# A change to a kernel

A Trainium2 kernel in Tile for eight cores. Each change is traced through the code before it is run; then its result is given, and at the end why.

## The inputs

From the reference program:

~~~python
D_MODEL = 1024
BATCH = 1
SEQ = 512
DEPTH = 1
CHUNK = 64
CONV_WIDTH = D_MODEL
CONV_K = 31
LRU_WIDTH = D_MODEL
LRU_HEADS = 8
LRU_HEAD_DIM = LRU_WIDTH // LRU_HEADS
LRU_CONV_K = 4
LRU_C = 8.0
N_BRANCH = 2
N_EXPERTS = 32
TOP_K = 4
D_EXPERT = D_MODEL
SWIGLU_LIMIT = 7.0
SWIGLU_ALPHA = 1.702
MOE_BLOCK = 128
LN_EPS = 1e-5
DEEPNORM_ALPHA = (2.0 * DEPTH) ** 0.25
DEEPNORM_BETA = (8.0 * DEPTH) ** -0.25
IN_COLS = 2 * CONV_WIDTH + 2 * LRU_WIDTH + N_BRANCH * D_MODEL
kernel_name = 'hybrid_conv_rglru_moe_block'
_first_inputs = setup_float32
~~~

The reference program's inputs, by name, type and shape, before any split over the cores:

~~~text
x: bfloat16 [1, 512, 1024]
c: bfloat16 [1, 1024]
w_ada: bfloat16 [1, 1024, 6144]
b_ada: bfloat16 [1, 6144]
w_in: bfloat16 [1, 1024, 6144]
b_in: bfloat16 [1, 6144]
w_cv_dw: bfloat16 [1, 31, 1024]
b_cv_dw: bfloat16 [1, 1024]
ln_cv_g: bfloat16 [1, 1024]
ln_cv_b: bfloat16 [1, 1024]
w_cv_out: bfloat16 [1, 1024, 1024]
w_lru_conv: bfloat16 [1, 4, 1024]
b_lru_conv: bfloat16 [1, 1024]
w_lru_a: bfloat16 [1, 8, 128, 128]
b_lru_a: bfloat16 [1, 1024]
w_lru_x: bfloat16 [1, 8, 128, 128]
b_lru_x: bfloat16 [1, 1024]
lru_lambda: bfloat16 [1, 1024]
w_lru_out: bfloat16 [1, 1024, 1024]
w_o: bfloat16 [1, 1024, 1024]
b_o: bfloat16 [1, 1024]
ln1_g: bfloat16 [1, 1024]
ln1_b: bfloat16 [1, 1024]
w_router: bfloat16 [1, 1024, 32]
b_router: bfloat16 [1, 32]
w_up: bfloat16 [1, 32, 1024, 2048]
b_up: bfloat16 [1, 32, 2048]
w_down: bfloat16 [1, 32, 1024, 1024]
b_down: bfloat16 [1, 32, 1024]
ln2_g: bfloat16 [1, 1024]
ln2_b: bfloat16 [1, 1024]
~~~

## The kernel

This version passes the check below.

~~~python
import concourse.bass as bass
from concourse import mybir
from concourse.masks import make_identity
BF = mybir.dt.bfloat16
F32 = mybir.dt.float32
I32 = mybir.dt.int32
ALU = mybir.AluOpType
ACT = mybir.ActivationFunctionType
AX = ("core_a", "core_b", "hbm")
RG = [list(range(8))]
ET = mybir.EngineType
ALPHA = 2.0 ** 0.25
EPS = 1e-5
KB = 1024
def input_shard_spec():
    return {
        "x": (None, AX, None),
        "w_ada": (None, None, AX),
        "b_ada": (None, AX),
        "w_cv_dw": (None, None, AX),
        "b_cv_dw": (None, AX),
        "w_lru_conv": (None, None, AX),
        "b_lru_conv": (None, AX),
        "b_lru_a": (None, AX),
        "b_lru_x": (None, AX),
        "lru_lambda": (None, AX),
        "w_lru_a": (None, AX, None, None),
        "w_lru_x": (None, AX, None, None),
        "w_up": (None, ("core_a", "core_b"), None, "hbm"),
        "b_up": (None, ("core_a", "core_b"), "hbm"),
        "w_down": (None, ("core_a", "core_b"), "hbm", None),
    }
def dep(tc, later, earlier, sync=True):
    cls = mybir.DependencyClass.Sync if sync else mybir.DependencyClass.NoSync
    tc.add_manual_dep(later.ins, earlier.ins.name, mybir.DependencyInfo(cls, mybir.DependencyReason.DATA), reason="queue depth")
def kernel(tc, ins, outs):
    nc = tc.nc
    V, A, G, T, Y = nc.vector, nc.scalar, nc.gpsimd, nc.tensor, nc.sync
    out = outs[0]
    pid_s = nc.sync.partition_id()
    pid_v = nc.vector.partition_id()
    with tc.sbuf_pool(name="const", bufs=1) as cp, tc.sbuf_pool(name="big", bufs=1) as bp, \
            tc.psum_pool(name="ps", bufs=1) as pp:
        def bank(tag="b", dt=F32, shape=None):
            return pp.tile(shape or [128, 512], dt, tag=tag, bufs=4 if tag == "b" else 2, name=tag)
        RE, RB, RA = 0, 48 * KB, 96 * KB
        class Bump:
            def __init__(self, base, size):
                self.o, self.end = base, base + size
            def __call__(self, name, shape, dt):
                n = 1
                for s in shape[1:]:
                    n *= s
                n *= 2 if dt == BF else 4
                n = (n + 31) // 32 * 32
                assert self.o + n <= self.end, (name, self.o, n, self.end)
                t = bp.tile(shape, dt, offset=self.o, name=name)
                self.o += n
                return t
        ra1 = Bump(RA, 64 * KB)
        rb1 = Bump(RB, 48 * KB)
        ident = cp.tile([128, 128], BF, name="ident")
        make_identity(nc, ident[:])
        onesb = cp.tile([128, 128], BF, name="onesb")
        V.memset(onesb[:], 1.0)
        onesm = cp.tile([128, 128], BF, name="onesm")
        V.memset(onesm[:], 1.0 / 1024)
        iota1 = cp.tile([128, 128], BF, name="iota1")
        iof = cp.tile([128, 128], F32, name="iof")
        G.iota(iof[:], pattern=[[1, 128]], base=1, channel_multiplier=0, allow_small_or_imprecise_dtypes=True)
        V.tensor_copy(iota1[:], iof[:])
        ltri = cp.tile([128, 128], BF, name="ltri")
        G.memset(ltri[:], 1.0)
        G.affine_select(out=ltri[:], in_=ltri[:], compare_op=ALU.is_gt, fill=0.0, base=0,
                        pattern=[[1, 128]], channel_multiplier=-1)
        nz = cp.tile([128, 8, 4], F32, name="nz")
        V.memset(nz[:], 1.0)
        V.memset(nz[:, :, 0:1], 0.0)
        ioi = cp.tile([128, 136], I32, name="ioi")
        G.iota(ioi[:, 0:128], pattern=[[1, 128]], base=128, channel_multiplier=-1)
        G.iota(ioi[:, 128:136], pattern=[[-16, 8]], base=128, channel_multiplier=1)
        V.tensor_scalar(ioi[:, 0:128], ioi[:, 0:128], 15, None, ALU.bitwise_and)
        V.tensor_scalar(ioi[:, 128:136], ioi[:, 128:136], 4, None, ALU.logical_shift_right)
        a16 = cp.tile([128, 128], BF, name="a16")
        V.tensor_scalar(a16[:], ioi[:, 0:128], 0.0, None, ALU.is_equal)
        b16 = cp.tile([128, 8], BF, name="b16")
        V.tensor_scalar(b16[:], ioi[:, 128:136], 8.0, None, ALU.is_equal)
        gx = cp.tile([128, 4, 8, 3], BF, name="gx")
        G.iota(gx[:, :, :, 1], pattern=[[0, 4], [0, 8]], base=0, channel_multiplier=1, allow_small_or_imprecise_dtypes=True)
        G.iota(gx[:, :, :, 2], pattern=[[128, 4], [0, 8]], base=0, channel_multiplier=0, allow_small_or_imprecise_dtypes=True)
        xt = ra1("xt", [64, 1024], BF)
        prm0 = cp.tile([14, 128], BF, name="prm0")
        prmw = cp.tile([35, 128], BF, name="prmw")
        prm1 = cp.tile([11, 128], BF, name="prm1")
        prm2 = cp.tile([56, 128], BF, name="prm2")
        def ld(o, i):
            return Y.dma_start(out=o, in_=i)
        def rows(t, r0, src):
            src = src[:] if isinstance(src, bass.DRamTensorHandle) else src
            ld(t[r0:r0 + src.shape[0], :], src)
        def v8(name):
            return ins[name][0].rearrange("(r p) -> r p", p=128)
        sorder = tc.manual_schedule(engines={ET.SP})
        sorder.__enter__()
        ld(xt[:], ins["x"][0])
        for t, r0, src in ((prm0, 0, v8("c")), (prm0, 8, v8("b_ada")), (prmw, 0, ins["w_cv_dw"][0]), (prmw, 31, ins["w_lru_conv"][0])):
            A.dma_start(out=t[r0:r0 + src.shape[0], :], in_=src[:] if isinstance(src, bass.DRamTensorHandle) else src)
        wada_at = ra1.o
        wada = ra1("wada", [128, 8, 768], BF)
        rw = Bump(wada_at, 12 * KB)
        stream = []
        depth = [4]
        def wdma(o, i):
            d = Y.dma_start(out=o, in_=i)
            if len(stream) >= depth[0]:
                dep(tc, d, stream[-depth[0]])
            stream.append(d)
            return d
        for h in range(4):
            stream.append(ld(wada[:, 2 * h:2 * h + 2, :],
                             ins["w_ada"][0].rearrange("(k p) n -> p k n", p=128)[:, 2 * h:2 * h + 2, :]))
        wlr = cp.tile([128, 2, 128], BF, name="wlr")
        rows(prm1, 6, ins["b_cv_dw"])
        rows(prm1, 7, ins["b_lru_conv"])
        rows(prm1, 8, ins["b_lru_a"])
        rows(prm1, 9, ins["b_lru_x"])
        rows(prm1, 10, ins["lru_lambda"])
        ld(prm1[0:6, :], ins["b_in"][0].rearrange("(s r p) -> r s p", s=6, p=128)[bass.ds(pid_s, 1)].rearrange("o s p -> (o s) p"))
        win = ra1("win", [128, 8, 6, 128], BF)
        winv = ins["w_in"][0].rearrange("(k p) (s r c) -> p k s r c", p=128, s=6, c=128)
        def load_win(s):
            return wdma(win[:, :, s, :], winv[:, :, s, bass.ds(pid_s, 1), :].rearrange("p k o c -> p k (o c)"))
        win2 = load_win(2)
        load_win(1)
        ld(wlr[:, 0, :], ins["w_lru_a"][0, 0])
        ld(wlr[:, 1, :], ins["w_lru_x"][0, 0])
        for s in (0, 3, 4, 5):
            load_win(s)
        wtok = {}
        for nm in ("w_lru_out", "w_cv_out", "w_o"):
            wt = rb1(nm, [128, 8, 1024], BF)
            wtok[nm] = wt
            for k in range(8):
                wdma(wt[:, k, :], ins[nm][0].rearrange("(k p) n -> p k n", p=128)[:, k, :])
        WSLOT = [RE, RE + 24 * KB, RA + 55 * KB, RB, RB + 24 * KB]
        def load_expert(e):
            off = WSLOT[e % 5]
            tu = bp.tile([128, 8, 1024], BF, offset=off, name=f"wu{e}")
            td = bp.tile([128, 4, 1024], BF, offset=off + 16 * KB, name=f"wd{e}")
            su = ins["w_up"][0, e].rearrange("(k p) n -> p k n", p=128)
            sd = ins["w_down"][0, e].rearrange("(k p) n -> p k n", p=128)
            for k in range(8):
                wdma(tu[:, k, :], su[:, k, :])
            for k in range(4):
                wdma(td[:, k, :], sd[:, k, :])
            return tu, td
        wt_e = {}
        wt_e[0] = load_expert(0)
        wt_e[1] = load_expert(1)
        ns = [0]
        def bcast(dst, src, **kw):
            ns[0] += 1
            with tc.collective(replica_groups=RG, shared_outs=[dst], sems=1, stream=f"x{ns[0]}") as cc:
                (recv,) = cc.sems
                inc = cc.remote_dma_broadcast_einops(dst, src, remote_sem=recv, **kw)
                cc.wait_inc(recv, inc, acquire=[dst])
        def ag(dst, src):
            bcast(dst, src, repeat="R p f -> S p R f")
        def a2a(dst, src):
            bcast(dst, src, rearrange="R p S f -> S p R f")
        def table(name):
            A.preload_act_table_set(name)
        NLE, SIG, GEL = "natural_log_exp_and_others", "sigmoid_and_others", "gelu_apprx_tanh_and_others"
        order = tc.manual_schedule(engines={ET.Activation})
        order.__enter__()
        dorder = tc.manual_schedule(engines={ET.DVE, ET.PE})
        dorder.__enter__()
        table(NLE)
        st6 = cp.tile([64, 2, 6], F32, name="st6")
        for h in range(2):
            V.bn_stats(st6[:, h, :], xt[:, 512 * h:512 * h + 512])
        mv = cp.tile([64, 2], F32, name="mv")
        V.bn_aggr(mv[:], st6[:])
        rx = cp.tile([64, 2], F32, name="rx")
        V.tensor_scalar(rx[:, 0:1], mv[:, 1:2], EPS, None, ALU.add)
        pst0 = bank("s", BF, [128, 14])
        T.transpose(pst0[:], prm0[:], ident[0:14, 0:14])
        c0 = cp.tile([128, 14], F32, name="c0")
        V.tensor_copy(c0[:], pst0[:])
        sg = cp.tile([128, 8], F32, name="sg")
        V.tensor_scalar(sg[:], c0[:, 0:8], -80.0, None, ALU.max)
        A.activation(rx[:, 1:2], rx[:, 0:1], ACT.Ln)
        A.activation(rx[:, 1:2], rx[:, 1:2], ACT.Exp, scale=-0.5)
        A.activation(sg[:], sg[:], ACT.Exp, scale=-1.0)
        xn = ra1("xn", [64, 1024], BF)
        xps = bank("b", BF, [128, 8, 64])
        xsnd = ra1("xsnd", [128, 512], BF)
        for h in range(2):
            V.tensor_scalar(xn[:, 512 * h:512 * h + 512], xt[:, 512 * h:512 * h + 512],
                            mv[:, 0:1], rx[:, 1:2], ALU.subtract, ALU.mult)
            for k in range(4 * h, 4 * h + 4):
                T.transpose(xps[:, k, :], xn[:, 128 * k:128 * k + 128], ident[0:64, 0:64])
        V.tensor_scalar(sg[:], sg[:], 1.0, None, ALU.add)
        V.reciprocal(sg[:], sg[:])
        scb = cp.tile([128, 8], BF, name="scb")
        V.tensor_tensor(scb[:], sg[:], c0[:, 0:8], ALU.mult)
        V.tensor_copy(xsnd[:], xps[:].rearrange("p k t -> p (k t)"))
        xnT = ra1("xnT", [128, 8, 512], BF)
        ag(xnT[:], xsnd[:])
        pstw = bank("s", BF, [128, 35])
        T.transpose(pstw[:], prmw[:], ident[0:35, 0:35])
        wcol = cp.tile([128, 35], BF, name="wcol")
        V.tensor_copy(wcol[:], pstw[:])
        wcf = cp.tile([128, 8], F32, name="wcf")
        V.tensor_copy(wcf[:], pstw[:, 0:8])
        dg = ra1("dg", [128, 31, 128], BF)
        dgl = cp.tile([128, 4, 128], BF, name="dgl")
        def diag(o, a, n):
            V.tensor_tensor(o, ident[:].unsqueeze(1).to_broadcast([128, n, 128]),
                            wcol[:, a:a + n].unsqueeze(2).to_broadcast([128, n, 128]), ALU.mult)
        diag(dgl[:], 31, 4)
        diag(dg[:, 6:12, :], 6, 6)
        mps = bank("s", F32, [128, 16])
        for c, k0, k1 in ((0, 0, 6), (8, 6, 8)):
            for j in range(6):
                for k in range(k0, k1):
                    T.matmul(mps[:, c + j:c + j + 1], lhsT=wada[:, k, 128 * j:128 * j + 128], rhs=scb[:, k:k + 1],
                             start=(k == k0), stop=(k == k1 - 1))
        mpa = cp.tile([128, 6], F32, name="mpa")
        msnd = cp.tile([128, 6], F32, name="msnd")
        dep(tc, win2, V.tensor_tensor(mpa[:], mps[:, 0:6], c0[:, 8:14], ALU.add))
        V.tensor_tensor(msnd[:], mps[:, 8:14], mpa[:], ALU.add)
        diag(dg[:, 12:18, :], 12, 6)
        mod = cp.tile([128, 8, 6], F32, name="mod")
        ag(mod[:], msnd[:])
        md = mod[:].rearrange("p r j -> p (r j)")
        SH1, SC1, G1, SH2, SC2, G2 = 0, 8, 16, 24, 32, 40
        xps2 = bank("b", BF, [128, 8, 64])
        for k in range(8):
            T.transpose(xps2[:, k, :], xt[:, 128 * k:128 * k + 128], ident[0:64, 0:64])
        xT = cp.tile([128, 8, 64], F32, name="xT")
        A.activation(xT[:], xps2[:], ACT.Copy, scale=ALPHA)
        wz = bank("g")
        for _ in range(10):
            T.matmul(wz[:], lhsT=ident[:], rhs=wada[:, 7, 0:512], start=True, stop=True)
        md1 = cp.tile([128, 48], F32, name="md1")
        mdi = V.tensor_scalar(md1[:], md, 1.0, None, ALU.add)
        mdc = cp.tile([128, 48], F32, name="mdc")
        V.tensor_copy(mdc[:], md)
        uT = ra1("uT", [128, 8, 512], BF)
        for k in range(8):
            uo = uT[:, k, :].rearrange("p (r t) -> p r t", r=8)
            ui = xnT[:].rearrange("p r (k t) -> p r k t", k=8)[:, :, k, :]
            if k in (4, 7):
                A.activation(uo, ui, ACT.Identity, bias=mdc[:, SH1 + k:SH1 + k + 1], scale=md1[:, SC1 + k:SC1 + k + 1])
            else:
                V.tensor_scalar(uo, ui, md1[:, SC1 + k:SC1 + k + 1], mdc[:, SH1 + k:SH1 + k + 1], ALU.mult, ALU.add)
        pst1 = bank("s", BF, [128, 11])
        T.transpose(pst1[:], prm1[:], ident[0:11, 0:11])
        c1 = cp.tile([128, 11], F32, name="c1")
        V.tensor_copy(c1[:], pst1[:])
        lam = c1[:, 10:11]
        sp = cp.tile([128, 6], F32, name="sp")
        V.tensor_scalar(sp[:, 0:1], lam, -1.0, None, ALU.mult)
        V.tensor_tensor(sp[:, 1:2], sp[:, 0:1], lam, ALU.min)
        A.activation(sp[:, 2:3], sp[:, 1:2], ACT.Exp)
        A.activation(sp[:, 2:3], sp[:, 2:3], ACT.Ln, bias=1.0)
        diag(dg[:, 18:24, :], 18, 6)
        V.scalar_tensor_tensor(sp[:, 4:5], sp[:, 0:1], 0.0, sp[:, 2:3], ALU.max, ALU.add)
        cs8 = cp.tile([128, 2], F32, name="cs8")
        V.tensor_scalar(cs8[:, 0:1], sp[:, 4:5], 8.0, None, ALU.mult)
        V.tensor_scalar(cs8[:, 1:2], sp[:, 4:5], -8.0, None, ALU.mult)
        table(SIG)
        diag(dg[:, 24:31, :], 24, 7)
        dorder.__exit__(None, None, None)
        def lated(o, i):
            dep(tc, G.dma_start(out=o, in_=i), mdi)
        def late(t, r0, src):
            src = src[:] if isinstance(src, bass.DRamTensorHandle) else src
            lated(t[r0:r0 + src.shape[0], :], src)
        late(prm2, 0, v8("ln_cv_g"))
        late(prm2, 8, v8("ln_cv_b"))
        late(prm2, 16, v8("b_o"))
        late(prm2, 24, v8("ln1_g"))
        late(prm2, 32, v8("ln1_b"))
        late(prm2, 40, v8("ln2_g"))
        late(prm2, 48, v8("ln2_b"))
        bupr = cp.tile([32, 256], BF, name="bupr")
        lated(bupr[:], ins["b_up"][0].rearrange("e (j n) -> (e j) n", n=256))
        brt = cp.tile([1, 32], BF, name="brt")
        lated(brt[:], ins["b_router"][:])
        wrb = cp.tile([128, 8, 32], BF, name="wrb")
        lated(wrb[:], ins["w_router"][0].rearrange("(k p) n -> p k n", p=128))
        snd1a = ra1("snd1a", [128, 8, 64], BF)
        snd1b = ra1("snd1b", [128, 8, 64], BF)
        snd2 = ra1("snd2", [128, 8, 2, 64], BF)
        def zmm(s):
            ps = bank()
            for k in range(8):
                T.matmul(ps[:], lhsT=win[:, k, s, :], rhs=uT[:, k, :], start=(k == 0), stop=(k == 7))
            return ps
        def v864(ap):
            return ap.rearrange("p (r t) -> p r t", r=8)
        NT = 6
        cacc = ra1("cacc", [128, 512], F32)
        yap = ra1("yap", [128, 544], BF)
        V.memset(yap[:, 0:30], 0.0)
        lz = ra1("lz", [128, 528], BF)
        V.memset(lz[:, 0:3], 0.0)
        ps_l = zmm(2)
        A.activation(lz[:, 3:515], ps_l[:], ACT.Identity, bias=c1[:, 2:3])
        ps_g = zmm(1)
        sga = ra1("sga", [128, 512], BF)
        A.activation(sga[:], ps_g[:], ACT.Sigmoid, bias=c1[:, 1:2])
        ps_lc = bank("g")
        for k in range(4):
            T.matmul(ps_lc[:], lhsT=dgl[:, k, :], rhs=lz[:, k:k + 512], start=(k == 0), stop=(k == 3))
        xbb = ra1("xbb", [128, 512], BF)
        V.tensor_scalar(xbb[:], ps_lc[:], c1[:, 7:8], None, ALU.add)
        xb = rw("xb", [128, 512], F32)
        V.tensor_scalar(xb[:], ps_lc[:], c1[:, 7:8], None, ALU.add)
        ps_v = zmm(0)
        V.scalar_tensor_tensor(yap[:, 30:542], ps_v[:], c1[:, 0:1], sga[:], ALU.add, ALU.mult)
        ps_ga = bank("g")
        T.matmul(ps_ga[:], lhsT=wlr[:, 0, :], rhs=xbb[:], start=True, stop=True)
        gta = rw("gta", [128, 512], F32)
        A.activation(gta[:], ps_ga[:], ACT.Sigmoid, bias=c1[:, 8:9])
        ps_gx = bank("g")
        T.matmul(ps_gx[:], lhsT=wlr[:, 1, :], rhs=xbb[:], start=True, stop=True)
        gtx = rw("gtx", [128, 512], F32)
        A.activation(gtx[:], ps_gx[:], ACT.Sigmoid, bias=c1[:, 9:10])
        tt = rw("tt", [128, 512], F32)
        A.activation(tt[:], gta[:], ACT.Tanh, scale=cs8[:, 0:1])
        V.tensor_scalar(tt[:], tt[:], 1e-30, None, ALU.max)
        V.tensor_tensor(gtx[:], gtx[:], xb[:], ALU.mult)
        V.tensor_scalar(cacc[:], yap[:, 0:512], wcf[:, 0:1], c1[:, 6:7], ALU.mult, ALU.add)
        for k in range(1, NT):
            V.scalar_tensor_tensor(cacc[:], yap[:, k:k + 512], wcf[:, k:k + 1], cacc[:], ALU.mult, ALU.add)
        ps_lg = zmm(3)
        table(GEL)
        gel = ra1("gel", [128, 512], BF)
        A.activation(gel[:], ps_lg[:], ACT.Gelu_apprx_tanh, bias=c1[:, 3:4])
        table(NLE)
        aa = rw("aa", [128, 512], F32)
        rr = rw("rr", [128, 512], F32)
        A.activation(rr[:], tt[:], ACT.Ln, bias=1.0)
        A.activation(tt[:], tt[:], ACT.Ln, scale=2.0)
        V.tensor_tensor(rr[:], tt[:], rr[:], ALU.subtract)
        A.activation(aa[:], gta[:], ACT.Exp, scale=cs8[:, 1:2])
        A.activation(rr[:], rr[:], ACT.Exp, scale=0.5)
        V.memset(rr[:, 0:1], 1.0)
        V.tensor_tensor(gtx[:], gtx[:], rr[:], ALU.mult)
        V.tensor_tensor_scan(tt[:], aa[:], gtx[:], 0.0, ALU.mult, ALU.add)
        V.tensor_tensor(snd1b[:], v864(tt[:]), v864(gel[:]), ALU.mult)
        pst = bank("s", BF, [128, 56])
        T.transpose(pst[:], prm2[:], ident[0:56, 0:56])
        c2 = cp.tile([128, 56], F32, name="c2")
        V.tensor_copy(c2[:], pst[:])
        LCG, LCB, BO, L1G, L1B, L2G, L2B = 0, 8, 16, 24, 32, 40, 48
        pst3 = bank("s", BF, [128, 2, 32])
        T.transpose(pst3[:, 0, :], bupr[:, 0:256:2], ident[0:32, 0:32])
        T.transpose(pst3[:, 1, :], bupr[:, 1:256:2], ident[0:32, 0:32])
        bup = cp.tile([128, 2, 32], F32, name="bup")
        V.tensor_copy(bup[:], pst3[:])
        gb = cp.tile([128, 8], F32, name="gb")
        V.tensor_tensor(gb[:], mdc[:, G1:G1 + 8], c2[:, BO:BO + 8], ALU.mult)
        G.tensor_tensor(xT[:], xT[:], gb[:].unsqueeze(2).to_broadcast([128, 8, 64]), ALU.add)
        ps_c = bank()
        for k in range(NT, 31):
            T.matmul(ps_c[:], lhsT=dg[:, k, :], rhs=yap[:, k:k + 512], start=(k == NT), stop=(k == 30))
        V.tensor_tensor(snd1a[:], v864(ps_c[:]), v864(cacc[:]), ALU.add)
        rcv1a = cp.tile([128, 8, 64], BF, name="rcv1a")
        a2a(rcv1a[:], snd1a[:])
        rcv1b = cp.tile([128, 8, 64], BF, name="rcv1b")
        a2a(rcv1b[:], snd1b[:])
        table(SIG)
        ps_m = []
        for i in range(2):
            ps_m.append(zmm(4 + i))
            A.activation(snd2[:, :, i, :], v864(ps_m[i][:]), ACT.Sigmoid, bias=c1[:, 4 + i:5 + i])
        table(NLE)
        rcv2 = cp.tile([128, 8, 128], BF, name="rcv2")
        a2a(rcv2[:], snd2[:].rearrange("p s i t -> p s (i t)"))
        rc2 = rcv2[:].rearrange("p r (i t) -> p r i t", i=2)
        ra2 = Bump(RA, 55 * KB)
        tk = Bump(RA + 10 * KB, 16 * KB)
        wt_e[2] = load_expert(2)
        def bc(ap):
            return ap.unsqueeze(1).to_broadcast([128, 8, 64])
        def bk(ap):
            return ap.unsqueeze(2).to_broadcast([128, 8, 64])
        tsq = cp.tile([128, 8, 2, 64], BF, name="tsq")
        def warm(n):
            wp = bank("g")
            for _ in range(n):
                T.matmul(wp[:], lhsT=ident[:], rhs=wsrc, start=True, stop=True)
        def ln_stats(t, nwarm=6, dve=False):
            if dve:
                V.tensor_tensor(tsq[:, :, 1, :], t, t, ALU.mult)
            else:
                A.activation(tsq[:, :, 1, :], t, ACT.Square)
            V.tensor_copy(tsq[:, :, 0, :], t)
            pss = bank("s", F32, [128, 2, 64])
            for k in range(8):
                T.matmul(pss[:].rearrange("p a t -> p (a t)"), lhsT=onesm[:], rhs=tsq[:, k].rearrange("p a t -> p (a t)"),
                         start=(k == 0), stop=(k == 7))
            warm(nwarm)
            m = cp.tile([128, 3, 64], F32, tag="lnst", bufs=2, name="lnst")
            V.tensor_copy(m[:, 0, :], pss[:, 0, :])
            V.tensor_tensor(m[:, 1, :], m[:, 0, :], m[:, 0, :], ALU.mult)
            V.scalar_tensor_tensor(m[:, 2, :], pss[:, 1, :], EPS, m[:, 1, :], ALU.add, ALU.subtract)
            V.tensor_scalar(m[:, 2, :], m[:, 2, :], EPS, None, ALU.max)
            A.activation(m[:, 2, :], m[:, 2, :], ACT.Ln)
            A.activation(m[:, 2, :], m[:, 2, :], ACT.Exp, scale=-0.5)
            return m[:, 0, :], m[:, 2, :]
        def affine(o, t, rs, g, b):
            V.tensor_tensor(t[:], t[:], bk(g), ALU.mult)
            V.tensor_tensor(t[:], t[:], bc(rs), ALU.mult)
            V.tensor_tensor(o[:], t[:], bk(b), ALU.add)
        tn = cp.tile([128, 8, 64], F32, name="tn")
        th = cp.tile([128, 8, 64], F32, name="th")
        ps_a, ps_b = bank(shape=[128, 8, 64]), bank(shape=[128, 8, 64])
        def tokmm(ps, w, src):
            for m in range(8):
                for k in range(8):
                    T.matmul(ps[:, m, :], lhsT=w[:, k, 128 * m:128 * m + 128], rhs=src[:, k, :],
                             start=(k == 0), stop=(k == 7))
        wsrc = rcv1a[:].rearrange("p r i -> p (r i)")
        porder = tc.manual_schedule(engines={ET.PE})
        porder.__enter__()
        mu, rs = ln_stats(rcv1a[:], 0, True)
        table(SIG)
        tokmm(ps_b, wtok["w_lru_out"], rcv1b[:])
        V.tensor_tensor(tn[:], rcv1a[:], bc(mu), ALU.subtract)
        yl = tk("yl", [128, 8, 64], BF)
        affine(tn, tn, rs, c2[:, LCG:LCG + 8], c2[:, LCB:LCB + 8])
        A.activation(th[:], tn[:], ACT.Sigmoid)
        table(NLE)
        V.tensor_tensor(yl[:], th[:], tn[:], ALU.mult)
        warm(5)
        V.tensor_tensor(tn[:], ps_b[:], rc2[:, :, 1, :], ALU.mult)
        tokmm(ps_a, wtok["w_cv_out"], yl[:])
        mb = tk("mb", [128, 8, 64], BF)
        V.tensor_tensor(th[:], ps_a[:], rc2[:, :, 0, :], ALU.mult)
        V.tensor_tensor(mb[:], tn[:], th[:], ALU.add)
        warm(3)
        ps_o = bank(shape=[128, 8, 64])
        tokmm(ps_o, wtok["w_o"], mb[:])
        V.tensor_tensor(tn[:], ps_o[:], bk(mdc[:, G1:G1 + 8]), ALU.mult)
        V.tensor_tensor(tn[:], tn[:], xT[:], ALU.add)
        def ln_apply(o, t, g, b):
            mu, rs = ln_stats(t[:])
            V.tensor_tensor(th[:], t[:], bc(mu), ALU.subtract)
            affine(o, th, rs, g, b)
        wt_e[3] = load_expert(3)
        hT = cp.tile([128, 8, 64], F32, name="hT")
        warm(4)
        ln_apply(hT, tn, c2[:, L1G:L1G + 8], c2[:, L1B:L1B + 8])
        u2 = tk("u2", [128, 8, 64], F32)
        warm(6)
        ln_apply(u2, hT, md1[:, SC2:SC2 + 8], mdc[:, SH2:SH2 + 8])
        warm(4)
        u2b = tk("u2b", [128, 8, 2, 64], BF)
        u2l = tk("u2l", [128, 8, 2, 64], BF)
        V.tensor_copy(u2b[:, :, 0, :], u2[:])
        A.activation(u2b[:, :, 1, :], u2[:], ACT.Copy)
        usnd = tk("usnd", [128, 64, 8], BF)
        A.activation(usnd[:].rearrange("p t k -> p k t"), u2b[:, :, 0, :], ACT.Copy)
        V.tensor_tensor(u2l[:, :, 0, :], u2[:], u2b[:, :, 0, :], ALU.subtract)
        V.tensor_copy(u2l[:, :, 1, :], u2l[:, :, 0, :])
        bdn = ra2("bdn", [32, 1024], BF)
        bdn_end = ra2.o
        U = ra2("U", [128, 8, 512], BF)
        ag(U[:], usnd[:].rearrange("p t k -> p (t k)"))
        ps_r = bank("s", F32, [128, 32])
        T.matmul(ps_r[:], lhsT=onesb[0:1, :], rhs=brt[:], start=True, stop=False)
        for k in range(8):
            T.matmul(ps_r[:], lhsT=u2b[:, k].rearrange("p a t -> p (a t)"), rhs=wrb[:, k, :], start=False, stop=False)
        for k in range(8):
            T.matmul(ps_r[:], lhsT=u2l[:, k].rearrange("p a t -> p (a t)"), rhs=wrb[:, k, :], start=False, stop=(k == 7))
        lg = cp.tile([128, 32], F32, name="lg")
        V.tensor_copy(lg[:], ps_r[:])
        m8 = cp.tile([128, 8], F32, name="m8")
        V.max(m8[:], lg[:])
        nm = cp.tile([128, 2], F32, name="nm")
        V.tensor_scalar(nm[:, 0:1], m8[:, 0:1], -1.0, None, ALU.mult)
        ex = cp.tile([128, 32], F32, name="ex")
        A.activation(ex[:], lg[:], ACT.Exp, bias=nm[:, 0:1])
        table("exp_and_others")
        warm(8)
        porder.__exit__(None, None, None)
        order.__exit__(None, None, None)
        em = cp.tile([128, 32], F32, name="em")
        sm = cp.tile([128, 2], F32, name="sm")
        V.scalar_tensor_tensor(em[:], lg[:], m8[:, 3:4], ex[:], ALU.is_ge, ALU.mult, accum_out=sm[:, 0:1])
        V.reciprocal(sm[:, 1:2], sm[:, 0:1])
        gsnd = cp.tile([128, 32], BF, name="gsnd")
        V.tensor_scalar(gsnd[:], em[:], sm[:, 1:2], None, ALU.mult)
        gall = cp.tile([128, 8, 32], BF, name="gall")
        ag(gall[:], gsnd[:])
        depth[0] = 6
        ld(bdn[:], ins["b_down"][0])
        wt_e[4] = load_expert(4)
        gtp = bank("s", BF, [32, 64])
        T.transpose(gtp[:], gsnd[0:64, :], ident[0:64, 0:64])
        gT = cp.tile([32, 64], BF, name="gT")
        V.tensor_copy(gT[:], gtp[:])
        assert ra2.o == RA + 10 * KB
        yacc = ra2("yacc", [128, 8, 512], F32)
        yw = cp.tile([128, 1024], BF, name="yw")
        sws = cp.tile([128, 512], BF, name="sws")
        G.memset(yw[:], 0.0)
        G.memset(sws[:], 0.0)
        rorder = tc.manual_schedule(engines={ET.PE, ET.DVE})
        rorder.__enter__()
        for h in range(2):
            gxi = V.tensor_copy(gx[64 * h:64 * h + 64, :, :, 0], gall[64 * h:64 * h + 64, h::2, bass.ds((pid_v // 2) * 8, 8)])
        dep(tc, G.memset(yacc[:], 0.0), gxi)
        mk = cp.tile([128, 8, 4], F32, name="mk")
        V.tensor_scalar(mk[:], gx[:, :, :, 0].rearrange("p g e -> p e g"), 0.0, None, ALU.is_gt)
        inc_ = cp.tile([128, 8, 4], F32, name="inc_")
        V.tensor_tensor_scan(inc_[:].rearrange("p e g -> p (e g)"), nz[:].rearrange("p e g -> p (e g)"),
                             mk[:].rearrange("p e g -> p (e g)"), 0.0, ALU.mult, ALU.add)
        mkb = cp.tile([128, 3, 8, 4], BF, name="mkb")
        V.tensor_copy(mkb[:, 0], mk[:])
        V.tensor_tensor(mkb[:, 1], inc_[:], mk[:], ALU.subtract)
        V.tensor_copy(mkb[:, 2], inc_[:])
        ps_p = bank("s", F32, [128, 2, 8, 4])
        T.matmul(ps_p[:, 0].rearrange("p e g -> p (e g)"), lhsT=ltri[:],
                 rhs=mkb[:, 0].rearrange("p e g -> p (e g)"), start=True, stop=False)
        T.matmul(ps_p[:, 0].rearrange("p e g -> p (e g)"), lhsT=onesb[:],
                 rhs=mkb[:, 1].rearrange("p e g -> p (e g)"), start=False, stop=True)
        T.matmul(ps_p[:, 1, :, 3], lhsT=onesb[:], rhs=mkb[:, 2, :, 3], start=True, stop=True)
        pm = cp.tile([128, 8, 4], F32, name="pm")
        V.scalar_tensor_tensor(pm[:], ps_p[:, 0], 1.0, mk[:], ALU.add, ALU.mult)
        pmb = cp.tile([128, 8, 4], BF, name="pmb")
        V.tensor_copy(pmb[:], pm[:])
        cnt = cp.tile([1, 12], I32, name="cnt")
        def counts():
            V.tensor_scalar(cnt[:, 0:8], ps_p[0:1, 1, :, 3], 63.0, None, ALU.add)
            V.tensor_scalar(cnt[:, 0:8], cnt[:, 0:8], 7, None, ALU.logical_shift_right)
            cev = cnt[:, 0:8].rearrange("p (a b) -> p a b", b=2)
            V.tensor_tensor(cnt[:, 8:12], cev[:, :, 0], cev[:, :, 1], ALU.max)
        yb_ = ra2("yb_", [128, 2, 1024], BF)
        sT_ = ra2("sT_", [128, 2, 512], BF)
        U16 = mybir.dt.uint16
        class WS:
            pass
        wss = []
        for i in range(4):
            q = WS()
            q.sel = ra2(f"sel{i}", [128, 4, 128], BF)
            q.xg = ra2(f"xg{i}", [128, 128, 8], BF)
            q.ix = cp.tile([128, 2, 8], BF, name=f"ix{i}")
            q.idx = cp.tile([128, 8], U16, name=f"idx{i}")
            q.wsl = cp.tile([128, 1], F32, name=f"wsl{i}")
            if i < 3:
                q.zz = ra2(f"zz{i}", [128, 2, 4, 128], BF)
                q.tg = wss[0].tg if i else ra2("tg", [128, 4, 128], BF)
            else:
                q.zz, q.tg = wss[2].zz, wss[2].tg
            wss.append(q)
        def select(q, lo, n, src):
            V.tensor_tensor(q.sel[:, :, lo:lo + n], iota1[:, 0:n].unsqueeze(1).to_broadcast([128, 4, n]),
                            src.unsqueeze(2).to_broadcast([128, 4, n]), ALU.is_equal)
        def slots(q, parts):
            psw = bank("s", F32, [128, 16])
            for lo, n, e in parts:
                for g in range(4):
                    T.matmul(psw[lo:lo + n, 0:3], lhsT=q.sel[:, g, lo:lo + n], rhs=gx[:, g, e, :],
                             start=(g == 0), stop=(g == 3))
            V.tensor_tensor(q.ix[:], b16[:].unsqueeze(1).to_broadcast([128, 2, 8]),
                            psw[:, 1:3].unsqueeze(2).to_broadcast([128, 2, 8]), ALU.mult)
            V.tensor_scalar(q.wsl[:], psw[:, 0:1], 0.5, None, ALU.mult)
            for i in range(2):
                T.matmul(psw[:, 8:16], lhsT=a16[:], rhs=q.ix[:, i, :], start=(i == 0), stop=(i == 1))
            V.tensor_scalar(q.idx[:], psw[:, 8:16], 4.0, None, ALU.mult)
        def gather(q):
            G.indirect_copy(q.xg[:].bitcast(I32), U[:].bitcast(I32).rearrange("p r (t k) -> p (r t) k", k=4), q.idx[:],
                            i_know_this_is_slow=True)
        def transp(q):
            pst_ = bank("s", BF, [128, 4, 128])
            for g in range(4):
                T.transpose(pst_[:, g, :], q.sel[:, g, :], ident[:])
            return pst_
        def tevac(o, pst_):
            A.activation(o, pst_[:].rearrange("p g t -> p (g t)"), ACT.Copy)
        def bias(e, n):
            return bup[:, :, 4 * e:4 * e + 4].unsqueeze(3).to_broadcast([128, 2, 4, n])
        def act1(q, *w):
            zg, zl, tg = q.zz[:, 0][w], q.zz[:, 1][w], q.tg[w]
            V.tensor_scalar(zg, zg, 7.0, None, ALU.min)
            A.activation(tg, zg, ACT.Tanh, scale=0.851)
            V.tensor_scalar(zl, zl, 7.0, -7.0, ALU.min, ALU.max)
            V.scalar_tensor_tensor(zl, zl, 1.0, zg, ALU.add, ALU.mult)
        def act2(q, *w):
            V.scalar_tensor_tensor(q.zz[:, 0][w], q.tg[w], 1.0, q.zz[:, 1][w], ALU.add, ALU.mult)
        FULL = slice(None)
        def up_pair(q, p, mid):
            for i in range(2):
                tu = wt_e[2 * p + i][0]
                w = (FULL, FULL, slice(64 * i, 64 * i + 64))
                ps = bank(shape=[128, 2, 4, 64])
                for j in range(4):
                    if (i, j) in mid:
                        mid[i, j]()
                    for par in range(2):
                        for k in range(8):
                            T.matmul(ps[:, par, j, :], lhsT=tu[:, k, 256 * j + par:256 * j + 256:2],
                                     rhs=q.xg[:, 64 * i:64 * i + 64, k], start=(k == 0), stop=(k == 7))
                V.tensor_tensor(q.zz[:, :, :, 64 * i:64 * i + 64], ps[:], bias(2 * p + i, 64), ALU.add)
                act1(q, *w)
                if i:
                    act2(q, FULL, FULL, slice(0, 64))
            act2(q, *w)
        def down_pair(q, p):
            for h in range(2):
                pd = bank("g")
                for j in range(4):
                    for i in range(2):
                        T.matmul(pd[64 * i:64 * i + 64, :], lhsT=q.zz[:, 0, j, 64 * i:64 * i + 64],
                                 rhs=wt_e[2 * p + i][1][:, j, 512 * h:512 * h + 512], start=(j == 0), stop=(j == 3))
                A.activation(yb_[:, p % 2, 512 * h:512 * h + 512], pd[:], ACT.Copy, scale=q.wsl[:])
        wso = cp.tile([128, 1], F32, name="wso")
        pws = [cp.tile([128, 4], BF, name=f"pws{i}") for i in range(2)]
        pwf = [cp.tile([128, 4], F32, name=f"pwf{i}") for i in range(2)]
        def oselect(e):
            V.tensor_copy(pws[e % 2][:], pwf[e % 2][:])
            select(wss[2 + e % 2], 0, 128, pws[e % 2][:])
        def oup(q, e, j0, nj):
            tu = wt_e[e][0]
            ps = bank(shape=[128, 2, nj, 128])
            for j in range(nj):
                for par in range(2):
                    c = 256 * (j0 + j) + par
                    for k in range(8):
                        T.matmul(ps[:, par, j, :], lhsT=tu[:, k, c:c + 255:2], rhs=q.xg[:, :, k],
                                 start=(k == 0), stop=(k == 7))
            V.tensor_tensor(q.zz[:, :, j0:j0 + nj, :], ps[:],
                            bup[:, :, 4 * e + j0:4 * e + j0 + nj].unsqueeze(3).to_broadcast([128, 2, nj, 128]), ALU.add)
        def odown(q, e):
            td = wt_e[e][1]
            pd = [bank("g"), bank("g")]
            for j0, j1 in ((0, 3), (3, 4)):
                for h in range(2):
                    for j in range(j0, j1):
                        T.matmul(pd[h][:], lhsT=q.zz[:, 0, j, :], rhs=td[:, j, 512 * h:512 * h + 512],
                                 start=(j == 0), stop=(j == 3))
            A.activation(yw[:, 0:512], pd[0][:], ACT.Copy, scale=wso[:])
            V.tensor_scalar(yw[:, 512:1024], pd[1][:], wso[:], None, ALU.mult)
        def combine(y, sT):
            for m in range(8):
                pc = bank()
                T.matmul(pc[:], lhsT=y[:, 128 * m:128 * m + 128], rhs=sT, start=True, stop=True)
                if m in (1, 3, 5):
                    ye = yev[:, m // 2, :]
                    A.activation(ye, pc[:], ACT.Copy)
                    G.tensor_tensor(yacc[:, m, :], yacc[:, m, :], ye, ALU.add)
                else:
                    V.tensor_tensor(yacc[:, m, :], yacc[:, m, :], pc[:], ALU.add)
        loops = [None]
        yev = ra2("yev", [128, 3, 512], BF)
        def over_expert(e, n):
            q = wss[2 + e % 2]
            kw = dict(iteration_sync="reg_based", keep_semaphores=True)
            if loops[0] is not None:
                kw["semaphores"] = loops[0].semaphores
            loop = tc.For_i(0, n, **kw)
            with loop as _:
                pst_ = transp(q)
                V.tensor_copy(wso[:], q.wsl[:])
                V.tensor_scalar(pwf[e % 2][:], pwf[e % 2][:], -128.0, None, ALU.add)
                oselect(e)
                oup(q, e, 0, 2)
                act1(q, FULL, slice(0, 2))
                act2(q, FULL, slice(0, 2))
                slots(q, [(0, 128, e)])
                oup(q, e, 2, 1)
                act1(q, FULL, slice(2, 3))
                act2(q, FULL, slice(2, 3))
                oup(q, e, 3, 1)
                act1(q, FULL, slice(3, 4))
                act2(q, FULL, slice(3, 4))
                gather(q)
                combine(yw, sws[:])
                tevac(sws[:], pst_)
                odown(q, e)
            loops[0] = loop
        def over_pair(p):
            for e in (2 * p, 2 * p + 1):
                over_expert(e, nc.values_load(cnt[0:1, e:e + 1], min_val=0, max_val=4))
        def pair_select(p):
            q = wss[p % 2]
            for i in range(2):
                select(q, 64 * i, 64, pmb[:, 2 * p + i, :])
        def pair_slots(p):
            q = wss[p % 2]
            slots(q, [(0, 64, 2 * p), (64, 64, 2 * p + 1)])
            gather(q)
        def over_select(p):
            for e in (2 * p, 2 * p + 1):
                V.tensor_scalar(pwf[e % 2][:], pm[:, e, :], -64.0, None, ALU.add)
                oselect(e)
        def over_slots(e):
            slots(wss[2 + e % 2], [(0, 128, e)])
            gather(wss[2 + e % 2])
        def residual():
            pb = bank("s", F32, [128, 8, 64])
            for m in range(8):
                T.matmul(pb[:, m, :], lhsT=bdn[:, 128 * m:128 * m + 128], rhs=gT[:], start=True, stop=True)
            V.tensor_tensor(tn[:], pb[:], bk(mdc[:, G2:G2 + 8]), ALU.mult)
            V.scalar_tensor_tensor(hT[:], hT[:], ALPHA, tn[:], ALU.mult, ALU.add)
        cms = {}
        pair_select(0)
        pair_slots(0)
        tevac(sT_[:, 0], transp(wss[0]))
        warm(7)
        counts()
        rorder.__exit__(None, None, None)
        for p in range(4):
            for e in {1: (5, 6), 2: (7,)}.get(p, ()):
                wt_e[e] = load_expert(e)
            if p == 3:
                rb3 = Bump(RE, 48 * KB)
                brow = rb3("brow", [1, 1024], BF)
                ld(brow[:], ins["ln2_b"][:])
                dgn = rb3("dgn", [128, 8, 128], BF)
            if p < 3:
                cms[p] = nc.values_load(cnt[0:1, 8 + p:9 + p], min_val=0, max_val=4)
            vorder = tc.manual_schedule(engines={ET.DVE, ET.Pool})
            vorder.__enter__()
            over_select(p)
            if p < 3:
                pair_select(p + 1)
            mid = {(1, 1): lambda: over_slots(2 * p + 1)}
            if p:
                mid[0, 2] = lambda: over_slots(2 * p)
            else:
                over_slots(0)
            if p < 3:
                mid[1, 0] = lambda: pair_slots(p + 1)
            up_pair(wss[p % 2], p, mid)
            if p == 1:
                residual()
            if p == 3:
                for k in range(8):
                    A.activation(dgn[:, k, :], ident[:], ACT.Copy, scale=c2[:, L2G + k:L2G + k + 1])
            if p:
                combine(yb_[:, (p - 1) % 2], sT_[:, (p - 1) % 2])
            if p < 3:
                tevac(sT_[:, (p + 1) % 2], transp(wss[(p + 1) % 2]))
            vorder.__exit__(None, None, None)
            down_pair(wss[p % 2], p)
            if p == 3:
                over_pair(p)
            else:
                with tc.If(cms[p] > 0, preferred_fallthrough_block=False):
                    over_pair(p)
        sorder.__exit__(None, None, None)
        yrs = []
        for hf in range(2):
            ts = slice(32 * hf, 32 * hf + 32)
            ysnd = bp.tile([128, 8, 8, 32], BF, offset=bdn_end + 4 * KB * hf, name=f"ysnd{hf}")
            yr = rb3(f"yr{hf}", [128, 8, 256], BF)
            for m in (0, 2, 4, 6, 7, 1, 3, 5):
                pc = bank(shape=[128, 8, 32])
                T.matmul(pc[:], lhsT=yb_[:, 1, 128 * m:128 * m + 128], rhs=v864(sT_[:, 1])[:, :, ts], start=True, stop=False)
                T.matmul(pc[:], lhsT=yw[:, 128 * m:128 * m + 128], rhs=v864(sws[:])[:, :, ts], start=False, stop=True)
                yo, ya = ysnd[:, :, m, :], v864(yacc[:, m, :])[:, :, ts]
                if hf and m in (2, 6):
                    ye = yev[:, m // 4, 256 * hf:256 * hf + 256]
                    A.activation(ye, pc[:].rearrange("p r t -> p (r t)"), ACT.Copy)
                    G.tensor_tensor(yo, ya, ye.rearrange("p (r t) -> p r t", r=8), ALU.add)
                else:
                    V.tensor_tensor(yo, pc[:], ya, ALU.add)
            a2a(yr[:], ysnd[:].rearrange("p s m t -> p s (m t)"))
            yrs.append(yr)
        def bk32(ap):
            return ap.unsqueeze(1).to_broadcast([128, 8, 32])
        forder = tc.manual_schedule(engines={ET.PE, ET.DVE, ET.Activation})
        forder.__enter__()
        lnf = [cp.tile([128, 3, 32], F32, name=f"lnf{i}") for i in range(2)]
        A.activation(lnf[0][:, 1, 0:1], sws[:, 0:1], ACT.Sqrt)
        pos = [None, None]
        def rsum(hf):
            pos[hf] = bank(shape=[128, 8, 32])
            for r in range(8):
                T.matmul(pos[hf][:].rearrange("p m t -> p (m t)"), lhsT=ident[:], rhs=yrs[hf][:, r, :],
                         start=(r == 0), stop=(r == 7))
        def keep(n):
            wp = bank("g")
            for _ in range(n):
                T.matmul(wp[:], lhsT=ident[:], rhs=dgn[:, 0:4, :].rearrange("p k c -> p (k c)"), start=True, stop=True)
        keep(4)
        rsum(0)
        def head(hf):
            ts = slice(32 * hf, 32 * hf + 32)
            t, sq = tn[:, :, ts], tsq[:, :, :, ts]
            V.tensor_tensor(t, pos[hf][:], mdc[:, G2:G2 + 8].unsqueeze(2).to_broadcast([128, 8, 32]), ALU.mult)
            V.tensor_tensor(t, t, hT[:, :, ts], ALU.add)
            V.tensor_copy(sq[:, :, 0, :], t)
            return t, sq
        keep(2)
        t, sq = head(0)
        for hf in range(2):
            A.activation(sq[:, :, 1, :], t, ACT.Square)
            pss = bank("s", F32, [128, 2, 32])
            for k in range(8):
                T.matmul(pss[:], lhsT=onesm[:], rhs=sq[:, k], start=(k == 0), stop=(k == 7))
            if hf == 0:
                rsum(1)
            keep(3)
            m = lnf[hf]
            V.tensor_copy(m[:, 0, :], pss[:, 0, :])
            V.tensor_tensor(m[:, 1, :], m[:, 0, :], m[:, 0, :], ALU.mult)
            V.scalar_tensor_tensor(m[:, 2, :], pss[:, 1, :], EPS, m[:, 1, :], ALU.add, ALU.subtract)
            V.tensor_scalar(m[:, 2, :], m[:, 2, :], EPS, None, ALU.max)
            A.activation(m[:, 2, :], m[:, 2, :], ACT.Sqrt)
            V.tensor_tensor(t, t, bk32(m[:, 0, :]), ALU.subtract)
            V.reciprocal(m[:, 2, :], m[:, 2, :])
            ob = cp.tile([128, 8, 32], BF, name=f"ob{hf}")
            V.tensor_tensor(ob[:], t, bk32(m[:, 2, :]), ALU.mult)
            if hf == 0:
                t, sq = head(1)
            pso = bank()
            px = [pso[32 * x:32 * x + 32, :] for x in range(2)]
            for x in range(2):
                T.matmul(px[x], lhsT=onesb[0:1, 0:32], rhs=brow[:, 512 * x:512 * x + 512], start=True, stop=False)
            for k in range(4):
                for x in range(2):
                    T.matmul(px[x][:, 128 * k:128 * k + 128], lhsT=ob[:, 4 * x + k, :], rhs=dgn[:, 4 * x + k, :],
                             start=False, stop=(k == 3))
            osnd = cp.tile([64, 512], BF, name=f"osnd{hf}")
            A.activation(osnd[:], pso[0:64, :], ACT.Copy)
            oall = rb3(f"oall{hf}", [64, 8, 512], BF)
            ag(oall[:], osnd[:])
            ov = out[0].rearrange("(r h p) (x d) -> h x p r d", h=2, p=32, x=2)
            for x in range(2):
                Y.dma_start(out=ov[hf, x], in_=oall[32 * x:32 * x + 32])
        forder.__exit__(None, None, None)
        tc.clear_semaphores(loops[0].semaphores)
~~~

## The check

Each version is built for the chip and then run in the instruction-level simulator with its race detector on. The run must end, and the outputs must be finite and agree with the reference within bounds. A version can fail by a data race, a semaphore race, a deadlock, NaN or inf, wrong values, a read of memory that it has not written, or a refusal by the build. The simulator fills memory that was never written with NaN and refuses most reads of bytes that still belong to an earlier tile. Tile gives a tile its slot at its first write; tiles of one tag take their slots in the order in which the code first writes them, while other ready work may be reordered; a deadlock over slots is found when the kernel is built.

## Change 1, to the kernel above

~~~diff
--- before.py
+++ after.py
@@ -51,7 +51,7 @@
                 n = 1
                 for s in shape[1:]:
                     n *= s
-                n *= 2 if dt == BF else 4
+                n *= 4 if dt in (F32, I32) else 2
                 n = (n + 31) // 32 * 32
                 assert self.o + n <= self.end, (name, self.o, n, self.end)
                 t = bp.tile(shape, dt, offset=self.o, name=name)
@@ -547,13 +547,18 @@
         class WS:
             pass
         wss = []
-        for i in range(4):
+        def oi(e):
+            return 2 + e % 2 + (2 if e >= 6 else 0)
+        late_at = Bump(RB, 24 * KB)
+        for i in range(6):
             q = WS()
-            q.sel = ra2(f"sel{i}", [128, 4, 128], BF)
-            q.xg = ra2(f"xg{i}", [128, 128, 8], BF)
-            q.ix = cp.tile([128, 2, 8], BF, name=f"ix{i}")
-            q.idx = cp.tile([128, 8], U16, name=f"idx{i}")
-            q.wsl = cp.tile([128, 1], F32, name=f"wsl{i}")
+            al = ra2 if i < 4 else late_at
+            q.sel = al(f"sel{i}", [128, 4, 128], BF)
+            q.xg = al(f"xg{i}", [128, 128, 8], BF)
+            sm_ = (lambda name, shape, dt: cp.tile(shape, dt, name=name)) if i < 4 else late_at
+            q.ix = sm_(f"ix{i}", [128, 2, 8], BF)
+            q.idx = sm_(f"idx{i}", [128, 8], U16)
+            q.wsl = sm_(f"wsl{i}", [128, 1], F32)
             if i < 3:
                 q.zz = ra2(f"zz{i}", [128, 2, 4, 128], BF)
                 q.tg = wss[0].tg if i else ra2("tg", [128, 4, 128], BF)
@@ -622,11 +627,12 @@
                                  rhs=wt_e[2 * p + i][1][:, j, 512 * h:512 * h + 512], start=(j == 0), stop=(j == 3))
                 A.activation(yb_[:, p % 2, 512 * h:512 * h + 512], pd[:], ACT.Copy, scale=q.wsl[:])
         wso = cp.tile([128, 1], F32, name="wso")
-        pws = [cp.tile([128, 4], BF, name=f"pws{i}") for i in range(2)]
-        pwf = [cp.tile([128, 4], F32, name=f"pwf{i}") for i in range(2)]
+        pws = [cp.tile([128, 4], BF, name=f"pws{i}") for i in range(2)] + [late_at(f"pws{i}", [128, 4], BF) for i in (2, 3)]
+        pwf = [cp.tile([128, 4], F32, name=f"pwf{i}") for i in range(2)] + [late_at(f"pwf{i}", [128, 4], F32) for i in (2, 3)]
         def oselect(e):
-            V.tensor_copy(pws[e % 2][:], pwf[e % 2][:])
-            select(wss[2 + e % 2], 0, 128, pws[e % 2][:])
+            i = oi(e) - 2
+            V.tensor_copy(pws[i][:], pwf[i][:])
+            select(wss[oi(e)], 0, 128, pws[i][:])
         def oup(q, e, j0, nj):
             tu = wt_e[e][0]
             ps = bank(shape=[128, 2, nj, 128])
@@ -661,7 +667,7 @@
         loops = [None]
         yev = ra2("yev", [128, 3, 512], BF)
         def over_expert(e, n):
-            q = wss[2 + e % 2]
+            q = wss[oi(e)]
             kw = dict(iteration_sync="reg_based", keep_semaphores=True)
             if loops[0] is not None:
                 kw["semaphores"] = loops[0].semaphores
@@ -669,7 +675,7 @@
             with loop as _:
                 pst_ = transp(q)
                 V.tensor_copy(wso[:], q.wsl[:])
-                V.tensor_scalar(pwf[e % 2][:], pwf[e % 2][:], -128.0, None, ALU.add)
+                V.tensor_scalar(pwf[oi(e) - 2][:], pwf[oi(e) - 2][:], -128.0, None, ALU.add)
                 oselect(e)
                 oup(q, e, 0, 2)
                 act1(q, FULL, slice(0, 2))
@@ -699,11 +705,11 @@
             gather(q)
         def over_select(p):
             for e in (2 * p, 2 * p + 1):
-                V.tensor_scalar(pwf[e % 2][:], pm[:, e, :], -64.0, None, ALU.add)
+                V.tensor_scalar(pwf[oi(e) - 2][:], pm[:, e, :], -64.0, None, ALU.add)
                 oselect(e)
         def over_slots(e):
-            slots(wss[2 + e % 2], [(0, 128, e)])
-            gather(wss[2 + e % 2])
+            slots(wss[oi(e)], [(0, 128, e)])
+            gather(wss[oi(e)])
         def residual():
             pb = bank("s", F32, [128, 8, 64])
             for m in range(8):
@@ -725,7 +731,7 @@
                 brow = rb3("brow", [1, 1024], BF)
                 ld(brow[:], ins["ln2_b"][:])
                 dgn = rb3("dgn", [128, 8, 128], BF)
-            if p < 3:
+            if p < 2:
                 cms[p] = nc.values_load(cnt[0:1, 8 + p:9 + p], min_val=0, max_val=4)
             vorder = tc.manual_schedule(engines={ET.DVE, ET.Pool})
             vorder.__enter__()
@@ -752,8 +758,9 @@
             vorder.__exit__(None, None, None)
             down_pair(wss[p % 2], p)
             if p == 3:
-                over_pair(p)
-            else:
+                over_pair(2)
+                over_pair(3)
+            elif p < 2:
                 with tc.If(cms[p] > 0, preferred_fallthrough_block=False):
                     over_pair(p)
         sorder.__exit__(None, None, None)
~~~

### Trace

1. Hunks in order.
- `Bump.__call__`: the element size is now 4 for F32 and I32 and 2 for all else. It was 2 for BF only.
- `wss`: six records instead of four. `oi(e)` is added. `late_at = Bump(RB, 24 * KB)` places `sel4`, `xg4`, `ix4`, `idx4`, `wsl4` and the same for 5. `zz` and `tg` of 4 and 5 alias those of `wss[2]`.
- `pws`, `pwf`: entries 2 and 3 are added in `late_at`. `oselect` indexes by `oi(e) - 2`.
- `over_expert`, `over_select`, `over_slots`: all index by `oi(e)`.
- `cms[p]` is loaded only for p < 2.
- After `down_pair`: p = 0 and 1 keep the `If`. p = 2 runs no overflow. p = 3 runs `over_pair(2)` and then `over_pair(3)`.

2. Does the new size rule change an old tile? The dtypes passed to Bump instances are BF and F32 (2 and 4 in both forms). The only new kind is U16 for `idx4` and `idx5`: 8*2 = 16 bytes, rounded to 32. Offsets of old tiles stay put.

3. Does `oi` separate what must be kept? e = 0..5 gives 2, 3, 2, 3, 2, 3. e = 6 gives 2+0+2 = 4, and e = 7 gives 2+1+2 = 5. In p = 3, `over_select(3)` writes `sel4`, `sel5`, `pws[2..3]` and `pwf[2..3]`, and `over_slots(6)`, `over_slots(7)` write `xg4`, `xg5`, `wsl4`, `wsl5`. The p = 2 contents of `wss[2]`, `wss[3]`, `pwf[0..1]` therefore survive until `over_pair(2)`. The scratch `zz`, `tg` of `wss[2]` is written by `oup` and `act1` inside each loop trip before `odown` reads it, so sharing it loses nothing.

4. Space in `late_at`. Per record: 1024 (`sel`) + 2048 (`xg`) + 32 + 32 + 32 = 3168 bytes; two make 6336. The four `pws`/`pwf` add 4*32 = 128. The total of 6464 is far below 24576.

5. Who owns RB..RB+24K when those tiles are first written? `WSLOT[3] = RB` holds expert 3 (3 % 5), loaded earlier; expert 8 does not exist. `wu3` and `wd3` are last read in p = 1, by `up_pair`, `down_pair` and `over_pair(1)`. The first write to `sel4` is in `over_select(3)` at p = 3. `WSLOT[4]` starts at RB+24K, just above. The earlier tiles are released before these are claimed, so this placement closes.

6. The postponed `over_pair(2)` reads `wt_e[4]` and `wt_e[5]`, through `oup` (`tu = wt_e[e][0]`) and `odown` (`td = wt_e[e][1]`). Do both stay in place through p = 3? Expert 4: `4 % 5 = 4`, at RB+24K. The loads after it are 5, 6, 7, with slots 0, 1, 2: RE, RE+24K, RA+55K. None touches slot 4, so expert 4 stays resident.

7. Expert 5: `5 % 5 = 0`, so `wu5` covers RE..RE+16K and `wd5` RE+16K..RE+24K. No later expert takes slot 0. At the top of p = 3, however, stands:
`rb3 = Bump(RE, 48 * KB)`, `brow = rb3("brow", [1, 1024], BF)`, `ld(brow[:], ins["ln2_b"][:])`, `dgn = rb3("dgn", [128, 8, 128], BF)`.
`brow` takes RE..RE+2048 and `dgn` RE+2048..RE+4096. Both lie inside `wu5`.

8. In the old order `over_pair(2)` ran at the end of p = 2, so the last access to `wu5` preceded `brow`. Now the order of code is:
(a) p = 3, `ld(brow[:], ...)` on SP;
(b) p = 3, ACT writes `dgn[:, k, :]` for k = 0..7;
(c) `down_pair(wss[1], 3)`;
(d) `over_pair(2)`, whose loop for e = 5 reads `tu[:, k, c:c + 255:2]` of `wu5`.
The reads in (d) are traced whatever the trip count is, since `over_expert` always builds its loop body.

9. What does Tile do with (a)? A tile gets its slot at its first write, and the release of the old holder depends on all its accessors. The accessors of `wu5` include the matmuls in (d). So the DMA to `brow` needs the release of `wu5`, which needs the e = 5 loop to have been scheduled.

10. Could the scheduler simply move (a) past the loop? `sorder` holds SP in code order from before the expert loads until after the p loop, so the `brow` load stays ahead of SP's part of the later loops. It is also traced in the straight code ahead of `tc.For_i(0, n, **kw)`, while the blocking accessors are inside that loop's body. With SP in code order, the loop cannot be entered before the `brow` load is placed, and that load cannot be placed before the loop's reads are. That is a closed cycle.

11. Does `dgn` offer another view? Its ACT writes are under no ACT manual order at that point, but they too are traced before the loop, and they need RE+2048..RE+4096, also held by `wu5`. The same cycle may form a second time. Neither write can proceed over live bytes and give merely wrong weights, because slot ownership comes before the write.

12. Remaining places. Expert 6 at RE+24K meets `yr` and `oall` only after the loops: `brow`, `dgn`, `yr0`, `yr1` take 12 KiB, and two `oall` tiles of 8 KiB reach 28 KiB, all written after `over_pair(3)`. Expert 7 takes slot 2, whose expert 2 ended in p = 1. These are clear.

13. `cms[2]` is neither loaded nor read: the `elif p < 2` matches `if p < 2`. The trip counts come from `cnt[0:1, e:e + 1]`, written by `counts()` long before. `yw` and `sws` are carried from e = 4 to e = 7 and added in the final block; each trip runs `combine(yw, sws[:])` before replacing them. `yb_[:, 0]` of pair 2 is combined in p = 3 before `down_pair` writes `yb_[:, 1]`. The arithmetic of the reordering is sound.

14. Weighing. The buffers given to pair 3 close, and the values would be right. The one fault is the lifetime of `wu5`: the move extends it past the first writes of `brow` and `dgn` at the same offset. It does not depend on data or timing and is met while the schedule is built, before any simulation. The forecast is a deadlock over slots at build time; a refused read of overlaid bytes would be the less likely form of the same fault.

Verdict before the run: it deadlocks (chance of passing: 4 in 100).

### Result

The version deadlocked.

~~~text
concourse.bass_interp.DeadlockException: Deadlock detected!
Tile yr0_3503 (needed by I-3537, InstRemoteDMABroadcastHostgenTriggerAnt from kernel.py::163) is waiting for a slot of tag 'offset=4096 bytes=4096 bufs=1 align_bytes=32' of pool 'big' (bufs=1); live tiles on the bytes of that tag's free slots: wu5_1690.
Tile oall0_3655 (needed by I-3657, InstRemoteDMABroadcastHostgenTriggerAnt from kernel.py::163) is waiting for a slot of tag 'offset=12288 bytes=8192 bufs=1 align_bytes=32' of pool 'big' (bufs=1); live tiles on the bytes of that tag's free slots: wd5_1691, wu5_1690.
Tile yr1_3542 (needed by I-3578, InstRemoteDMABroadcastHostgenTriggerAnt from kernel.py::163) is waiting for a slot of tag 'offset=8192 bytes=4096 bufs=1 align_bytes=32' of pool 'big' (bufs=1); live tiles on the bytes of that tag's free slots: wu5_1690.
Tile oall1_3699 (needed by I-3701, InstRemoteDMABroadcastHostgenTriggerAnt from kernel.py::163) is waiting for a slot of tag 'offset=20480 bytes=8192 bufs=1 align_bytes=32' of pool 'big' (bufs=1); live tiles on the bytes of that tag's free slots: wd5_1691, wu6_1704.
Tile dgn_2588 (needed by I-2761, InstActivation from kernel.py::753) is waiting for a slot of tag 'offset=2048 bytes=2048 bufs=1 align_bytes=32' of pool 'big' (bufs=1); live tiles on the bytes of that tag's free slots: wu5_1690.
Tile brow_2586 (needed by I-2587, InstDMACopy from kernel.py::97) is waiting for a slot of tag 'offset=0 bytes=2048 bufs=1 align_bytes=32' of pool 'big' (bufs=1); live tiles on the bytes of that tag's free slots: wu5_1690.
If tiles on the same bytes must be live at the same time, give one of them other bytes, for example with offset= or a larger ring window.
Core 0, ins I-2822, InstTensorLoad from kernel.py::697 deadlocked waiting for instruction I-2587, InstDMACopy from kernel.py::97 to start in instruction I-2822
[cut]
~~~

## Trying a fix

Steps 7 to 9 found it: `brow_2586` (offset 0) and `dgn_2588` (offset 2048) wait on `wu5_1690`, so I-2822 waits for I-2587. Both are first written, in the order of code, before `over_pair(2)`; `late_at` has 24576 - 6464 = 18112, whereas RE stays occupied until the loops end.

~~~diff
--- before.py
+++ after.py
@@ -729,7 +729,7 @@
             if p == 3:
                 rb3 = Bump(RE, 48 * KB)
-                brow = rb3("brow", [1, 1024], BF)
+                brow = late_at("brow", [1, 1024], BF)
                 ld(brow[:], ins["ln2_b"][:])
-                dgn = rb3("dgn", [128, 8, 128], BF)
+                dgn = late_at("dgn", [128, 8, 128], BF)
             if p < 2:
                 cms[p] = nc.values_load(cnt[0:1, 8 + p:9 + p], min_val=0, max_val=4)
~~~

`brow` and `dgn` now follow `wu3`, last read in p = 1, so neither waits on a loop. `late_at` reaches 10560 of 24576 bytes. `yr` and `oall` move down to RE..RE+24K, over expert 5 alone, and are first written after the loops. The remaining risk is a hidden fault from dropping the `If` of p = 2, or a remote write ahead of the longer-lived `wu5`; both look small. Chance of passing: 84 in 100.

The patched version passed the check.

The run confirms that the build ends and that race detector and values hold for the check's data; the patched version was not run on a chip. It cures the fault and gives up only 4096 bytes of `late_at`. The forecast's "neither waits on a loop" is false: `wu3` is also read in the e = 3 loop of `over_pair(1)`, but that loop is traced before both tiles.

## Why change 1 failed

The deciding rule is that a tile waits for the live tile on its bytes, and the message states it. It closes a cycle when the reads that would free those bytes are held behind an instruction that waits for the tile's own first write, here I-2822, which line 697 makes a trip-count load of `over_pair`. In the first kernel `over_pair(2)` ran at the end of p = 2, before `brow`, so expert 5's last reads came first.

On a chip. The build stops while the instructions are being ordered, so no program exists and nothing reaches a chip.

The trace in hindsight. The forecast was right, by the real cause. Steps 7 to 10 decided it: the byte overlap, then the order on SP. Step 12 is false in "Expert 6 at RE+24K meets `yr` and `oall`": in the failing version `yr0` and `yr1` cover 4096 to 12288 and `oall0` 12288 to 20480, all below 24576. Only `oall1`, 20480 to 28672, reaches `wu6`, as the message shows. Its "all written after `over_pair(3)`" does not hold for `brow` and `dgn`, which are first written ahead of the loops, as step 8 has it. Step 10 argued from builder behaviour that nothing printed before the run stated; the message then showed an InstTensorLoad held behind the `brow` load, though it does not print the engine. The second cycle of step 11 is not shown: the printed lines list `dgn` as waiting on `wu5`, but the one chain in them runs through the `brow` load, and the patch moves both tiles at once. The patched version's run agrees with steps 3 to 6 and 13: the six records, the placement at RB and the postponed arithmetic passed for the check's inputs. It does not show how many overflow trips those inputs caused.

To carry over. When work is postponed past a later phase in a kernel with hand-placed offsets, list every buffer it still reads and check it against each tile first written in between at those bytes, above all a load on a queue held in code order.
